# A change to a kernel

A Trainium2 kernel in raw Bass. Each change is traced through the code before it is run; then its result is given, and at the end why.

## The inputs

From the reference program:

~~~python
D_MODEL = 2048
BATCH = 1
SEQ = 256
DEPTH = 1
CHUNK = 64
N_MEM = 256
N_BRANCH = 3
D_CONV = D_MODEL // 2
CONV_WIDTH = 31
ATTN_HEAD_DIM = 64
D_ATTN = D_MODEL // 2
N_ATTN_HEADS = D_ATTN // ATTN_HEAD_DIM
LEFT_CHUNKS = 8
BAND = LEFT_CHUNKS + 1
MAX_REL = 256
N_MEM_HEADS = 4
D_MEM = D_MODEL // 2
MEM_HEAD_DIM = D_MEM // N_MEM_HEADS
D_FF = ((8 * D_MODEL // 3 + 255) // 256) * 256
FFN_CONV_WIDTH = 3
D_IN = 2 * D_CONV + 3 * D_ATTN + D_MEM + N_BRANCH * D_MODEL
SPLITS = (2 * D_CONV, 2 * D_CONV + 3 * D_ATTN, 2 * D_CONV + 3 * D_ATTN + D_MEM)
EPS = 1e-6
NEG_INF = -1e30
HEAD_DIM = 64
N_MIXERS = 4
HEADS_PER_MIXER = 8
GROUP_WIDTH = HEADS_PER_MIXER * HEAD_DIM
MIX_WIDTH = N_MIXERS * GROUP_WIDTH
N_HEADS_TOTAL = N_MIXERS * HEADS_PER_MIXER
SCALE = HEAD_DIM ** -0.5
REL_BUCKETS = 32
REL_MAX_DIST = 2048
DILATED_CONFIGS = ((128, 1), (512, 4), (2048, 16))
SWA_WINDOW = 128
SWA_KV_HEADS = 2
MOBA_BLOCK = 256
MOBA_TOPK = 3
NSA_KV_HEADS = 2
NSA_CMP_BLOCK = 32
def setup_inputs(seed=0):
    out = dict(first_inputs(seed))
    for name, value in second_inputs(seed + 1).items():
        if name != "x":
            out[name + "_2"] = value
    return out
def setup_inputs(seed=0):
    import zlib
    import numpy as np
    out = dict(_drawn_inputs(seed))
    spreads = {}
    factors = {'mem_norm_g': 7.987,
     'gate_b': 2.787,
     'conv_b': 2.804,
     'conv_ln_b': 5.496,
     'rel_bias': 4.691,
     'ffn_conv_b': 2.709,
     'norm1_g_2': 8.0,
     'norm2_g_2': 3.362,
     'nsa_pe_k_2': 8.0,
     'nsa_cmp_w1_k_2': 2.932,
     'nsa_cmp_w2_k_2': 2.779,
     'sinks_2': 64.0,
     'mix_norm_g_2': 8.0,
     'final_g_2': 7.968}
    for name, (base, spread) in spreads.items():
        noise = np.random.default_rng([zlib.crc32(name.encode()), seed]).standard_normal(out[name].shape)
        drawn = base * np.exp(spread * noise) if base else spread * noise
        out[name] = __import__('jax').numpy.asarray(drawn.astype(out[name].dtype))
    for name, factor in factors.items():
        out[name] = (out[name] * factor).astype(out[name].dtype)
    return out
~~~

## The kernel

This version passes the check below. Parts that the changes do not touch are left out, as marked.

~~~python
from contextlib import ExitStack, contextmanager
import numpy as np
import concourse.bass as bass
from concourse import mybir
F32 = mybir.dt.float32
F32R = mybir.dt.float32r
U32 = mybir.dt.uint32
ALU = mybir.AluOpType
ACT = mybir.ActivationFunctionType
AX = mybir.AxisListType
P = 128
S = 256
D = 2048
DC = D // P
# ... lines 15 to 21 left out
NE = 16
EPS = 1e-6
# ... lines 24 to 201 left out
NORMS = [("mem", 16), ("x", 16), ("lnmean", 8), ("lnvar", 8), ("ffn", 16), ("final", 16),
         ("norm1", 16), ("mixb", 4), ("mixd", 4), ("mixa", 4), ("mixc", 4), ("norm2", 16), ("final2", 16)]
NORM_AT = {n: k for k, (n, _) in enumerate(NORMS)}
FAST = ["ffn", "norm1", "norm2"]
PRE_AT, _at = {}, 0
for _name, _n in NORMS:
    PRE_AT[_name] = _at
    _at += 0 if _name in ["mem", "lnmean", "final"] + FAST else _n
RUN = ["mem", "x", "ffn", "final", "norm2", "final2"]
GROUPS = {n: 3 if n in RUN else 0 if n in ("lnmean", "norm1") else k // 4 for n, k in NORMS}
SQ_AT, _at = {}, 0
for _name, _ in NORMS:
    SQ_AT[_name] = _at
    _at += GROUPS[_name]
ROOTS = ["mem", "x", "lnvar", "ffn", "norm1", "final", "mixb", "mixd", "mixa", "mixc", "norm2", "final2"]
ROOT_AT = {n: k for k, n in enumerate(ROOTS)}
SPLITS = [("mem", 16), ("x", 16), ("oa", 8), ("om", 8), ("cv", 8), ("merged", 16), ("ffn", 16),
          ("norm1", 16), ("mixb", 4), ("mixd", 4), ("mixa", 4), ("mixc", 4), ("norm2", 16)]
SPLIT_AT, _at = {}, 0
for _name, _n in SPLITS:
    SPLIT_AT[_name] = (_at, _n)
    _at += _n
def split_end(name):
# ... lines 225 to 231 stand in the diff
          cmpmask_d, tab_d, sinks_d, rbias_d, router_d, gd_d, w2_d, pe_d, grp_d, tri_d, out, fbias_d):
    with ExitStack() as ctx:
        def sb(name, shape, dt=F32):
            return ctx.enter_context(nc.sbuf_tensor(name, shape, dt))
# ... lines 236 to 252 left out
        ones = sb("ones", [P, P])
        ident = sb("ident", [P, P])
        small = sb("small", [P, 912])
        rstd = sb("rstd", [P, S])
# ... lines 257 to 266 left out
        psS = psY[:, 0:2, :]
        psP = psY[:, 2, :]
        psO = psY[:, 3, :]
        psN = psO[:, 0:S]
        psF = psY[:, 2, 0:S]
        psM = psO[:, S:2 * S]
# ... lines 273 to 275 left out
        L = {n: sem(f"loaded_{n}") for n in
             ("par", "par_mem", "mem0", "mem1", "mem2", "mem3", "x", "x_again", "ident", "tables", "sinks", "cmp", "gd", "router", "crow")}
        names = ["ones_set", "squares_ready", "sums_part", "variance_ready", "std_ready", "normed_ready",
                 "act_hi_ready", "act_lo_ready", "scores_ready", "max_ready", "exp_ready", "recip_ready",
                 "probs_ready", "probs_transposed", "probs_copied", "pv_ready", "head_out", "centered",
                 "conv_in", "conv_done", "dve_step", "merged_ready", "taps_done",
# ... lines 282 to 288 stand in the diff
                 "gate_lower", "gate_whole", "up_lower", "scattered", "scatter_added", "output_stored", "final_ready", "masks_set", "c_act",
                 "mean_sums", "lanes_added", "ffn_lower", "ffn_y", "gates_half", "lower_copied", "lower_pairs", "gated_product", "gate_done", "glu_done", "wo_added", "pool_step", "last_squares", "gain_squares", "gain_lanes",
                 "gain_last_squares", "gain_sums", "rstd_ready", "normed_pairs", "tail_chunk",
                 "carried", "pre_ready", "rstd_columns", "rstd_columns_copied", "conv_lane", "centred_lane", "first_hi", "first_lo"]
        W = {n: sem(n) for n in names}
# ... lines 294 to 302 left out
        def chunks(a, n):
            return pool[:, a:a + n, :]
        def flat(a, n):
            return pool[:, a:a + n, :].rearrange("p c s -> p (c s)")
        X, MEMX, KM, VM = 0, 16, 32, 40
        QM, Q, CV = 48, 56, 64
        K, V = 16, 24
        SQ = 64
# ... lines 311 to 313 left out
        B0, B1, B2 = 0, 16, 32
        H = 32
        ADA, CROW = (0, 8, 62), 52
        US, YS, HF = 20, 25, 48
# ... lines 318 to 334 stand in the diff
        def one(name, src, c):
            return cv[:, c, :] if name in ("cv", "lnvar") else pool[:, src + c, :]
        us = flat(US, 5)[:, 0:4 * (S + 2)].rearrange("p (c s) -> p c s", c=4)
        _cols = [0]
# ... lines 339 to 350 left out
        aff = col(2 * NE)
        w8, m8, g8 = col(8), col(16), col(16)
        score, emask, picked = col(2 * NE), col(2 * NE), col(2 * NE)
        pair, gi2, one_hot, gid, best = col(8), col(2), col(8), col(4), col(4)
        cw, cw_big, cw_sum, in_group, rank8, rank, key = col(8), col(8), col(2), col(8), col(8), col(2), col(6)
        cs = col(12)
        rcol = col(2)
# ... lines 358 to 363 left out
        def _(sp):
# ... lines 365 to 393 left out
            for g in range(4):
                sp.dma_start(chunks(MEMX + 4 * g, 4), mem_d[:, 4 * g:4 * g + 4, :]).then_inc(L[f"mem{g}"], 16)
# ... lines 396 to 437 left out
            sp.wait_ge(W["group_ids"], 1)
# ... lines 439 to 463 left out
            for p in range(8):
                sp.wait_ge(W["final_ready"], p + 1)
                sp.dma_start(out[:, 2 * p:2 * p + 2, :], chunks(PRE + 2 * p, 2)).then_inc(W["output_stored"], 16)
            sp.wait_ge(W["output_stored"], 128)
        @block.scalar
        def _(act):
            def split(t):
# ... lines 471 to 474 left out
                nc.scalar.activation(w_hi[:, t.k % SPL, :], raw[:, t.k % RAW, :], ACT.Copy).then_inc(hi_done, 1)
# ... lines 476 to 517 left out
            def square(name, g, src, sq=SQ):
                at = SQ_AT[name] + g
                wait(act, W["sums_part"], at - 1)
                nc.scalar.activation(chunks(sq + 4 * (at % 2), 4), (cv[:, 4 * g:4 * g + 4, :] if name == "lnvar" else chunks(src + 4 * g, 4)),
                                     ACT.Square).then_inc(W["squares_ready"], 1)
            def group_squares(name, g, src, sq):
                if g == 0:
                    wait(act, W["sums_part"], SQ_AT[name])
                if g == 2:
                    act.wait_ge(W["lanes_added"], 3 * RUN.index(name) + 1)
                nc.scalar.activation(chunks(sq + 4 * (g % 2), 4), chunks(src + 4 * g, 4), ACT.Square)\
                    .then_inc(W["squares_ready"], 1)
            def last_square(name, c, src, sq):
                if c == 0:
                    act.wait_ge(W["lanes_added"], 3 * RUN.index(name) + 2)
                nc.scalar.activation(pool[:, sq + 4 + c, :], pool[:, src + 12 + c, :], ACT.Square)\
                    .then_inc(W["last_squares"], 1)
            def gain_square(g, c):
                if c == 0 and g > 1:
                    act.wait_ge(W["gain_lanes"], g - 1)
                ins = nc.scalar.activation(pool[:, GAIN_SQ + 4 * (g % 2) + c, :], pool[:, H + 4 * g + c, :], ACT.Square,
                                           scale=pc("final_norm_g", 4 * g + c))
                if g == 3:
                    ins.then_inc(W["gain_last_squares"], 1)
# ... lines 542 to 551 stand in the diff
                    nc.scalar.activation(a_hi[:, c:c + 2, :], chunks(src + c, 2), ACT.Copy).then_inc(W["act_hi_ready"], 2)
            def hi_shifted(name, src, bias, part=range(DC)):
                for c in part:
                    pair_waits(name, c)
                    nc.scalar.activation(a_hi[:, c, :], pool[:, src + c, :], ACT.Identity, bias=bias[:, c:c + 1])\
                        .then_inc(W["act_hi_ready"], 1)
            def std(name):
                act.wait_ge(W["variance_ready"], NORM_AT[name] + 1)
                nc.scalar.activation(var[:, :], var[:, :], ACT.Sqrt).then_inc(W["std_ready"], 1)
            def hi(name, src, dst, bias=None, pre=None, part=None):
                for c in range(SPLIT_AT[name][1]) if part is None else part:
                    if pre:
                        act.wait_ge(W["normed_ready"], PRE_AT[pre] + c + 1)
                    nc.scalar.activation(a_hi[:, dst + c, :], one(name, src, c), ACT.Identity,
                                         bias=zero if bias is None else bias[:, c:c + 1])\
                        .then_inc(W["act_hi_ready"], 1)
            def attend(units, at, scratch, ticks=None):
                n = len(units)
                for u in range(n + 3) if ticks is None else ticks:
# ... lines 571 to 579 left out
                    if u < n:
                        unit, slot = units[u], (at + u) % 2
                        act.wait_ge(W["max_ready"], at + u + 1)
                        for qt in range(2):
# ... lines 584 to 589 left out
                            if unit["kind"] == "sink":
                                h = unit["head"]
                                last = nc.scalar.activation(esink[:, j:j + 1], nmx[:, j:j + 1], ACT.Exp,
                                                            bias=sinks[:, h:h + 1])
# ... lines 594 to 613 left out
            act.dma_start(ident[:, :], ident_d).then_inc(L["ident"], 16)
            split(Tile(2))
            for k in range(HC):
# ... lines 617 to 620 left out
                if k == 1:
                    act.dma_start(chunks(X, DC), x_d).then_inc(L["x"], 16)
# ... lines 623 to 654 left out
            for n in range(2 * HC):
# ... lines 656 to 660 left out
                nc.scalar.activation(pool[:, GLU + n % 4, :], lower_sums(t), ACT.Copy).then_inc(W["lower_copied"], 1)
# ... lines 662 to 666 left out
            def gate_sigmoid(n):
                t = Tile(BASE["gates"] + n)
                act.wait_ge(emptied["D"], t.emptied("D"))
                nc.scalar.activation(pool[:, gate_slot(n), :], pool[:, gate_slot(n), :], ACT.Sigmoid,
                                     bias=pc("gate_b", n)).then_inc(W["gate_done"], 1)
            act.wait_ge(W["conv_in"], 2 + HC)
            for n in range(3 * DC):
# ... lines 674 to 680 left out
                nc.scalar.activation(pool[:, gate_slot(n), :], lower_sums(t), ACT.Copy).then_inc(W["lower_copied"], 1)
# ... lines 682 to 705 left out
            for k in range(HC):
                lower_pair("ym", k)
                if k == 1:
                    std("lnvar")
                    for c in range(HC):
                        act.wait_ge(W["normed_ready"], PRE_AT["lnvar"] + c + 1)
                        nc.scalar.activation(cv[:, c, :], cv[:, c, :], ACT.Silu,
                                             bias=pc("ln_b", c)).then_inc(W["cv_silu"], 1)
# ... lines 714 to 728 left out
            for k in range(DC):
# ... lines 730 to 735 left out
                nc.scalar.activation(pool[:, PRE + k, :], pool[:, H + k, :], ACT.Identity, bias=zero,
                                     scale=pc("ffn_norm_g", k)).then_inc(W["pre_ready"], 1)
# ... lines 738 to 740 left out
            def up_lower(t, k, g, half):
                act.wait_ge(W["pairs_read"], 4 * g + (2 * half + k // 2 + 1))
                act.wait_ge(used, (t + k).count())
                nc.scalar.activation(us[:, k, 2:2 + S], psT[:, (t + k).k % 2, S:2 * S], ACT.Copy).then_inc(W["ffn_lower"], 1)
            def up_last_tap(t, k, g, half):
                f = 8 * g + (4 * half + k)
                act.wait_ge(emptied["D"], (t + k).emptied("D"))
                nc.scalar.activation(pool[:, YS + k, :], us[:, k, 2:2 + S], ACT.Identity, scale=pc("fconv_w", 2 * 88 + f),
                                     bias=pc("fconv_b", f)).then_inc(W["ffn_y"], 1)
# ... lines 750 to 752 left out
            def hidden_hi(t, g):
                act.wait_ge(W["pairs_read"], 4 * g + 6)
                act.wait_ge(used, t.count())
                nc.scalar.activation(h_hi[:, :, :], chunks(HF, 4), ACT.Copy).then_inc(W["hidden_hi"], 1)
            def ffn_groups():
# ... lines 758 to 793 left out
                nc.scalar.activation(h_hi[:, 3, :], pool[:, HF + 3, :], ACT.Copy).then_inc(W["hidden_hi"], 1)
# ... lines 795 to 818 left out
            act.wait_ge(W["variance_ready"], NORM_AT["norm1"] + 1)
            nc.scalar.activation(pool[:, VAR2, :], pool[:, VAR2, :], ACT.Sqrt, bias=zero, scale=1.0 / D)\
                .then_inc(W["std_ready"], 1)
# ... lines 822 to 830 left out
            nc.scalar.activation(hflat[:, 0:384], flat(GDRAW, 2)[:, 0:384], ACT.Copy).then_inc(W["gd_hi"], 1)
            def mix_squares(m):
                name = "mix" + m
                act.wait_ge(W["sums_part"], SQ_AT[name])
# ... lines 835 to 837 left out
            def mix_hi(m):
# ... lines 839 to 841 left out
                for c in range(4):
                    act.wait_ge(W["normed_ready"], PRE_AT[name] + c + 1)
                    dst = h_hi[:, c, :] if m == "b" else a_hi[:, 4 * "dac".index(m) + c, :]
                    nc.scalar.activation(dst, pool[:, q + c, :], ACT.Copy).then_inc(W["act_hi_ready"], 1)
            def cmp_hi(r):
# ... lines 847 to 849 left out
                nc.scalar.activation(hflat[:, 512:992], flat(KP, 2)[:, 0:480], ACT.Copy).then_inc(W["cmp_hi"], 1)
            for n, (kind, dest, x) in enumerate(SECOND):
# ... lines 852 to 867 left out
                if n == 8:
                    act.wait_ge(W["gd_sums"], 1)
                    nc.scalar.activation(pool[0:24, GSIG, :], psO[0:24, 0:S], ACT.Sigmoid).then_inc(W["gd_sigmoid"], 1)
# ... lines 871 to 878 left out
                elif kind == "rows":
                    act.wait_ge(used, t.count())
                    sums = psT[:, SLOT2[n], 0:S]
                    if dest - K2 in SECOND_KEYS:
                        nc.scalar.activation(pool[:, dest, :], sums, ACT.Identity, bias=zero, scale=upper_half)
                        nc.scalar.activation(pool[:, SECOND_KEYS[dest - K2], :], sums, ACT.Identity, bias=zero,
                                             scale=lower_half).then_inc(emptied["A"], 1)
                    else:
                        nc.scalar.activation(pool[:, dest, :], sums, ACT.Copy, scale=x).then_inc(emptied["A"], 1)
# ... lines 888 to 893 left out
            for g in range(4):
                if g < 3:
                    act.wait_ge(emptied["D"], OWN[:BASE["moe"] - 3 + g].count("D"))
                    group_squares("norm2", g, H, SQ)
                for c in range(4 * g, 4 * g + 4):
                    if g == 3:
                        if c < 15:
                            act.wait_ge(W["tail_chunk"], 3 + c - 11)
                        else:
                            act.wait_ge(emptied["D"], OWN[:BASE["moe"]].count("D"))
# ... lines 904 to 913 stand in the diff
            def token_copies(part):
                for n in part:
                    act.wait_ge(W["tokens_turned"], n + 1)
                    nc.scalar.activation(flat(XT + 8 * (n % 2) + 2 * (n // 2), 2),
                                         psT[:, n % 4 // 2, 512 * (n % 2):512 * (n % 2) + 512], ACT.Copy)\
# ... lines 919 to 925 stand in the diff
            token_copies(range(2, 4))
            hi_shifted("norm2", PRE2, mod[:, 48:64], range(12, DC))
            token_copies(range(4, 6))
            t = Tile(BASE["moe"])
            wait(act, used, (t + -SPL).count())
            for p in range(4):
# ... lines 932 to 935 left out
                nc.scalar.activation(w_hi[:, t.k % SPL, 512 * p:512 * p + 512], raw[:, t.k % RAW, 512 * p:512 * p + 512],
                                     ACT.Copy).then_inc(W["expert_hi"] if p < 3 else hi_done, 1)
# ... lines 938 to 941 left out
            pairs = psS.rearrange("p a b -> p (a b)")
            nc.scalar.activation(pt_r[:, :, :].rearrange("p c s -> p (c s)"), pairs[:, 0:3 * S], ACT.Copy)
            nc.scalar.activation(cs, pairs[:, 3 * S:3 * S + 12], ACT.Copy).then_inc(W["perms_copied"], 1)
# ... lines 945 to 980 left out
            def window_hi(s, part):
                n = P if s < 3 else HT
                for b in part:
                    act.wait_ge(W["gathered"], 4 * GATHERED_AS[s] - 3 + b)
                    src = psY[:, b, :] if s == 3 else psT[:, 0, 512 * (b % 2):512 * (b % 2) + 512]
                    nc.scalar.activation(xw_hi[:, 4 * b:4 * b + 4, 0:n],
                                         src.rearrange("p (c t) -> p c t", c=4)[:, :, 0:n],
                                         ACT.Copy).then_inc(W["window_hi"], 1)
            def group_sums(e, n):
                act.wait_ge(used, down_at(e) + n + 1)
                nc.scalar.activation(flat(YS2 + 2 * n, 2), psY[:, n, :], ACT.Copy).then_inc(W["group_out"], 1)
# ... lines 992 to 1041 left out
            def final_gain(c):
                nc.scalar.activation(pool[:, PRE + c, :], pool[:, H + c, :], ACT.Identity, bias=zero,
                                     scale=pc("final2_g", c)).then_inc(W["pre_ready"], 1)
# ... lines 1045 to 1068 left out
        def _(pe):
            def idle_products(n, into=None):
                for _ in range(n):
                    nc.tensor.matmul(psS[:, 1, 0:P] if into is None else into, ones[:, :], ones[:, :],
                                     start=True, stop=True)
# ... lines 1074 to 1209 left out
            def norm_part(name, g, sq=SQ, into=psN):
# ... lines 1211 to 1215 left out
                last.then_inc(W["sums_part"], 1)
            def run_lane(name, lane, into=psN, start=True):
                wait(pe, W["variance_ready"], NORM_AT[name])
                pe.wait_ge(W["lanes_added"], 3 * RUN.index(name) + 3)
                nc.tensor.matmul(into, ones[:, :], pool[:, lane, :], start=start, stop=False)
            def run_last(name, c, sq, into=psN):
                pe.wait_ge(W["last_squares"], 4 * RUN.index(name) + c + 1)
                last = nc.tensor.matmul(into, ones[:, :], pool[:, sq + 4 + c, :], start=False,
                                        stop=c == 3 and name not in ("final", "final2"))
                if c == 3 and name != "final2":
                    last.then_inc(W["sums_part"], 3)
# ... lines 1227 to 1230 left out
            def norm(name, sq=SQ, into=psN):
                wait(pe, W["variance_ready"], NORM_AT[name])
# ... lines 1233 to 1310 left out
            for k in range(4, HC):
                feature_major(Tile(BASE["km"] + k))
                if k == 6:
                    pe.wait_ge(L["ident"], 16)
                    pe.wait_ge(W["rstd_ready"], 1)
# ... lines 1316 to 1330 left out
            pe.wait_ge(W["variance_ready"], 2)
# ... lines 1332 to 1355 left out
            nc.tensor.matmul(psN, ones[:, :], var[:, :], start=True, stop=True).then_inc(W["mean_sums"], 1)
            for k in range(4, HC):
                half_width(Tile(BASE["ya"] + k), 0)
            for k in range(HC):
                half_width(Tile(BASE["ym"] + k), 8, None if k else "om")
                if k == 1:
                    pe.wait_ge(W["variance_ready"], NORM_AT["lnvar"])
                    pe.wait_ge(W["centred_lane"], 1)
                    nc.tensor.matmul(psN, ones[:, :], pool[:, SQLN, :], start=True, stop=True).then_inc(W["sums_part"], 2)
# ... lines 1365 to 1379 left out
            def ffn_groups():
# ... lines 1381 to 1428 left out
                wait(pe, W["variance_ready"], NORM_AT["final"])
                for c in range(4):
                    if c == 3:
                        pe.wait_ge(W["lanes_added"], 3 * RUN.index("final") + 3)
# ... lines 1433 to 1449 left out
            def narrow_turned(n, src):
                for tt in range(2):
                    last = nc.tensor.transpose(psO[:, S + tt * n:S + tt * n + n], pool[0:n, src, tt * P:tt * P + P],
                                               ident[0:n, 0:n])
                return last
# ... lines 1455 to 1527 left out
            def second_ticks(n, half):
                for m in "bdac":
                    if n == MIX_STEP[m] + 1 and half == 0:
                        pe.wait_ge(W["variance_ready"], NORM_AT["mix" + m] + 1)
# ... lines 1532 to 1535 left out
            def mix_sums(m):
# ... lines 1537 to 1539 left out
                pe.wait_ge(W["variance_ready"], NORM_AT[name])
                pe.wait_ge(W["squares_ready"], SQ_AT[name] + 1)
                for c in range(4):
                    last = nc.tensor.matmul(psM, ones[:, :], pool[:, SQM + c, :], start=c == 0, stop=c == 3)
                last.then_inc(W["sums_part"], 1)
            for n in range(len(SECOND)):
# ... lines 1546 to 1553 left out
                if n == 7:
                    pe.wait_ge(W["gd_lo"], 1)
                    pe.wait_ge(W["variance_ready"], NORM_AT["norm1"] + 1)
                    narrow(24).then_inc(W["gd_sums"], 1)
                if n == 9:
                    pe.wait_ge(W["gd_sigmoid"], 1)
                    narrow_turned(24, GSIG).then_inc(W["gd_turned"], 1)
# ... lines 1561 to 1565 left out
            def logits(part):
                for c in part:
                    if c < 12:
                        pe.wait_ge(emptied["D"], OWN[:BASE["moe"] - 3 + c // 4].count("D"))
                    elif c < 15:
# ... lines 1571 to 1601 stand in the diff
                tt = n % 2
                for c in range(4):
                    dst = psT[:, n % 4 // 2, 512 * (n % 2) + P * c:512 * (n % 2) + P * c + P]
                    ch = 4 * (n // 2) + c
                    chunk_split("norm2", ch)
# ... lines 1607 to 1612 stand in the diff
                pe.wait_ge(W["one_hot"], 1)
                pe.wait_ge(L["router"], 32)
                tri = flat(TRI, 1)[:, P:2 * P]
                nc.tensor.matmul(psP[:, 0:4], ones[:, :], one_hot[:, 0:4], start=True, stop=False)
                nc.tensor.matmul(psP[:, 0:4], ones[:, :], one_hot[:, 4:8], start=False, stop=True)
                nc.tensor.matmul(psP[:, 4:8], tri, one_hot[:, 0:4], start=True, stop=True)
                nc.tensor.matmul(psP[:, 8:12], ones[:, :], one_hot[:, 0:4], start=True, stop=False)
# ... lines 1620 to 1628 stand in the diff
                for s in range(3):
                    for tt in range(2):
                        nc.tensor.transpose(pairs[:, s * S + tt * P:s * S + tt * P + P],
                                            pool[:, PERM + s, tt * P:tt * P + P], ident[:, :])
# ... lines 1633 to 1719 left out
            def window_down(e, n):
# ... lines 1721 to 1728 left out
                for c in range(4):
# ... lines 1730 to 1732 left out
                    first, end = opens(e) and c == 0, closes(e) and c == 3
# ... lines 1734 to 1840 left out
            wait(pe, W["variance_ready"], NORM_AT["final2"])
            pe.wait_ge(W["lanes_added"], 3 * RUN.index("final2") + 2)
# ... lines 1843 to 1845 left out
            pe.wait_ge(W["lanes_added"], 3 * RUN.index("final2") + 3)
            for c in range(2):
                last = nc.tensor.matmul(psF, ones[:, :], pool[:, HF + c, :], start=False, stop=c == 1)
            last.then_inc(W["sums_part"], 3)
        @block.vector
        def _(dve):
            step = Tally(W["dve_step"])
            def link(ins):
                dve.wait_ge(step.sem, step.add(ins))
# ... lines 1855 to 1868 left out
            def root(name, width, src=psN):
                m = NORM_AT[name]
                dve.wait_ge(W["sums_part"], SQ_AT[name] + GROUPS[name])
                nc.vector.tensor_scalar(var[:, :], src, 1.0 / width, EPS, ALU.mult, ALU.add)\
                    .then_inc(W["variance_ready"], 1)
                dve.wait_ge(W["std_ready"], m + (1 if m < NORM_AT["lnmean"] else 0))
                nc.vector.reciprocal(rstd[:, :], var[:, :]).then_inc(W["rstd_ready"], 1)
                dve.wait_ge(W["rstd_ready"], ROOT_AT[name] + 1)
            def root_both():
                dve.wait_ge(W["gain_sums"], 1)
                nc.vector.tensor_scalar(var[:, :], psN, 1.0 / D, EPS, ALU.mult, ALU.add)\
                    .then_inc(W["variance_ready"], 1)
                dve.wait_ge(W["variance_ready"], NORM_AT["final"] + 1)
                nc.vector.scalar_tensor_tensor(pool[:, VAR2, :], var[:, :], EPS * D, psM, ALU.mult, ALU.add)\
                    .then_inc(W["variance_ready"], 1)
                dve.wait_ge(W["std_ready"], NORM_AT["final"])
                nc.vector.reciprocal(pool[:, RSTD2, :], pool[:, VAR2, :]).then_inc(W["rstd_ready"], 1)
                dve.wait_ge(W["rstd_ready"], ROOT_AT["norm1"] + 1)
            def by_pairs(name, src, rows, bias=None):
                def scaled(p):
                    pair = chunks(src + 2 * p, 2)
                    nc.vector.tensor_tensor(pair, pair, rows.unsqueeze(1).to_broadcast([P, 2, S]), ALU.mult)\
                        .then_inc(W["normed_pairs"], 1)
# ... lines 1892 to 1902 left out
            def normed(name, src, dst, gain, part=None):
                for c in range(dict(NORMS)[name]) if part is None else part:
                    nc.vector.scalar_tensor_tensor(one(name, dst, c), one(name, src, c), gain[:, c:c + 1],
                                                   rstd[:, :], ALU.mult, ALU.mult).then_inc(W["normed_ready"], 1)
# ... lines 1907 to 1977 left out
            nc.vector.memset(ones[:, :], 1.0).then_inc(W["ones_set"], 1)
# ... lines 1979 to 2000 left out
                    nc.vector.tensor_copy(pool[:, KM + k, :], psT[:, t.k % 2, 0:S]).then_inc(emptied["D"], 1)
# ... lines 2002 to 2019 left out
            for k in range(HC):
# ... lines 2021 to 2026 left out
                if k == 7:
                    dve.wait_ge(W["rstd_columns"], 1)
                    nc.vector.tensor_copy(rcol, psP[:, 0:2]).then_inc(W["rstd_columns_copied"], 1)
# ... lines 2030 to 2042 left out
                nc.vector.scalar_tensor_tensor(dst, src, scale, dst, ALU.mult, ALU.add).then_inc(emptied["D"], 1)
# ... lines 2044 to 2074 left out
                nc.vector.tensor_tensor(glu, psT[:, t.k % 2, 0:S], glu, ALU.add).then_inc(emptied["D"], 1)
# ... lines 2076 to 2106 left out
                    nc.vector.tensor_tensor(gate, psT[:, t.k % 2, 0:S], gate, ALU.add).then_inc(emptied["D"], 1)
# ... lines 2108 to 2118 left out
                    nc.vector.tensor_tensor(whole, halves[:, :, 0, :], whole, ALU.add).then_inc(emptied["D"], 1)
# ... lines 2120 to 2131 left out
            nc.vector.tensor_scalar(rstd[:, :], psN, 1.0 / HALF, None, ALU.mult).then_inc(W["variance_ready"], 1)
            dve.wait_ge(W["variance_ready"], NORM_AT["lnmean"] + 1)
# ... lines 2134 to 2157 left out
                    nc.vector.tensor_tensor(h, psT[:, t.k % 2, 0:S], h, ALU.add).then_inc(emptied["D"], 1)
# ... lines 2159 to 2161 left out
            dve.wait_ge(W["pre_ready"], 16)
# ... lines 2163 to 2183 left out
                nc.vector.tensor_tensor(u, psT[:, (t + k).k % 2, 0:S], u, ALU.add).then_inc(emptied["D"], 1)
# ... lines 2185 to 2198 left out
                nc.vector.tensor_tensor(a, psT[:, (t + k).k % 2, :], a, ALU.add).then_inc(emptied["D"], 1)
# ... lines 2200 to 2323 left out
                nc.vector.tensor_copy(c_x, psT[0:2 * NCMP, SLOT2[n], 0:P]).then_inc(emptied["D"], 1)
# ... lines 2325 to 2332 left out
            def gelu_copied(r):
                dve.wait_ge(W["cmp_gelu_turned"], r + 1)
                nc.vector.tensor_copy(c_gt, psP[:, P:P + 2 * NCMP]).then_inc(W["cmp_gelu_copied"], 1)
            def cmp_ready(r):
# ... lines 2337 to 2341 left out
                else:
                    ins = nc.vector.tensor_copy(values_c[0:NCMP, :], psP[0:NCMP, 0:P])
# ... lines 2344 to 2347 left out
            def mix_variance(m):
                name = "mix" + m
                dve.wait_ge(W["sums_part"], SQ_AT[name] + 1)
                nc.vector.tensor_scalar(var[:, :], psM, 2.0 / HALF, EPS, ALU.mult, ALU.add)\
                    .then_inc(W["variance_ready"], 1)
            def mix_normed(m):
                name, q = "mix" + m, Q2 + MIX_Q[m]
                dve.wait_ge(W["std_ready"], NORM_AT[name])
                nc.vector.reciprocal(rstd[:, :], var[:, :]).then_inc(W["rstd_ready"], 1)
                dve.wait_ge(W["rstd_ready"], ROOT_AT[name] + 1)
                normed(name, q, q, pc("mix2_g", MIX_Q[m], 4))
            def mix_lo(m):
                name, q = "mix" + m, Q2 + MIX_Q[m]
                for c in range(4):
                    dve.wait_ge(W["act_hi_ready"], SPLIT_AT[name][0] + c + 1)
                    hi_c, lo_c = (h_hi[:, c, :], h_lo[:, c, :]) if m == "b" else \
                        (a_hi[:, 4 * "dac".index(m) + c, :], a_lo[:, 4 * "dac".index(m) + c, :])
                    nc.vector.tensor_tensor(lo_c, pool[:, q + c, :], hi_c.bitcast(F32), ALU.subtract)\
                        .then_inc(W["act_lo_ready"], 1)
            def router_parts():
                dve.wait_ge(L["router"], 32)
# ... lines 2369 to 2377 stand in the diff
                for m in "bdac":
                    if n == MIX_STEP[m] + 1:
                        mix_variance(m)
                if t.k + AHEAD < BASE["moe"]:
# ... lines 2382 to 2388 left out
                if n == 11:
                    dve.wait_ge(W["std_ready"], NORM_AT["norm1"])
                    nc.vector.reciprocal(rstd[:, :], var[:, :]).then_inc(W["rstd_ready"], 1)
                    dve.wait_ge(W["rstd_ready"], ROOT_AT["final"] + 1)
                if 18 <= n < 34:
                    c = n - 18
                    nc.vector.scalar_tensor_tensor(pool[:, H + c, :], pool[:, H + c, :], pc("final_norm_g", c), rstd[:, :],
                                                   ALU.mult, ALU.mult).then_inc(W["carried"], 1)
                if kind == "out":
                    dve.wait_ge(used, t.count())
                    dve.wait_ge(W["carried"], 16)
                    for c in range(4 * x, 4 * x + 4):
                        h = pool[:, H + c, :]
# ... lines 2402 to 2428 left out
                elif n == 9:
                    dve.wait_ge(W["gd_turned"], 1)
                    nc.vector.tensor_copy(gd, psO[:, S:S + 48]).then_inc(W["gd_ready"], 1)
                    dve.wait_ge(L["sinks"], 16 * SMALL_LOADS)
# ... lines 2433 to 2447 stand in the diff
                pair = chunks(PRE2 + 2 * p, 2)
                nc.vector.tensor_tensor(pair, pair, rows.unsqueeze(1).to_broadcast([P, 2, S]), ALU.mult)\
                    .then_inc(W["normed_pairs"], 1)
            def pair_lo(p):
                act_lo("norm2", PRE2, 0, bias=mod[:, 48:64], part=range(2 * p, 2 * p + 2))
            pair_scaled(0)
# ... lines 2454 to 2467 stand in the diff
                return x.unsqueeze(2).to_broadcast([P, 2, n])
            def per_row(x, n):
                return x.unsqueeze(1).to_broadcast([P, 2, n])
            def first_tile():
# ... lines 2472 to 2488 left out
            link(nc.vector.tensor_tensor(by_tile(score), by_tile(aff), per_row(rb, NE), ALU.add))
# ... lines 2490 to 2495 left out
            link(nc.vector.tensor_tensor(by_tile(pair), sums[:, :, 0, :], sums[:, :, 1, :], ALU.max))
            link(nc.vector.tensor_tensor(by_tile(g8)[:, :, 0:4], by_tile(g8)[:, :, 0:4], by_tile(pair), ALU.max))
            ranked(by_tile(g8))
            link(nc.vector.tensor_copy(gi2, idx[:, :, 0]))
            nc.vector.tensor_tensor(by_tile(one_hot), per_row(iota[:, 0:4], 4), per_tile(gi2, 4), ALU.is_equal)\
                .then_inc(W["one_hot"], 1)
            link(nc.vector.tensor_tensor(by_tile(emask), per_row(grp, NE), per_tile(gi2, NE), ALU.is_equal))
            link(nc.vector.tensor_tensor(score, score, emask, ALU.mult))
            pair_lo(2)
            dve.wait_ge(W["group_counts"], 1)
            link(nc.vector.scalar_tensor_tensor(w8[:, 0:4], psP[:, 0:4], 4.0, iota[:, 0:4], ALU.mult, ALU.subtract))
            link(nc.vector.max(m8[:, 0:8], w8))
# ... lines 2508 to 2515 stand in the diff
                                         gi2.unsqueeze(1).to_broadcast([P, 4, 2]), ALU.is_equal))
            nc.vector.reduce_sum(rank, by_tile(rank8), AX.X)
            link(nc.vector.tensor_scalar(emask, emask, -NEG, NEG, ALU.mult, ALU.add))
            nc.vector.scalar_tensor_tensor(key.rearrange("p (s t) -> p s t", t=2), rank.unsqueeze(1).to_broadcast([P, 3, 2]),
# ... lines 2520 to 2527 left out
            link(nc.vector.tensor_tensor(picked, picked, aff, ALU.mult))
            link(nc.vector.reduce_sum(by_tile(cw), picked.rearrange("p (t g e) -> p t e g", t=2, e=4), AX.X))
            link(nc.vector.reduce_sum(cw_sum, by_tile(cw), AX.X))
            link(nc.vector.reciprocal(cw_sum, cw_sum))
# ... lines 2532 to 2534 left out
            for s in range(3):
                for tt in range(2):
                    slots = pool[:, PERM + s, tt * P:tt * P + P]
                    numbers = flat(TRI, 1)[:, 0:P]
                    if s == 2:
                        slots = slots.rearrange("p (h t) -> p h t", h=2)
                        numbers = flat(TRI, 1)[:, 0:HT].unsqueeze(1).to_broadcast([P, 2, HT])
# ... lines 2542 to 2694 left out
            for p in range(8):
                dve.wait_ge(W["pre_ready"], 32 + 2 * p + 2)
# ... lines 2697 to 2700 left out
        def _(pl):
            def attend(units, at, scratch):
                for u, unit in enumerate(units):
                    pl.wait_ge(W["recip_ready"], at + u + 1)
# ... lines 2705 to 2711 left out
            def link(ins):
                pl.wait_ge(step.sem, step.add(ins))
            def lane_group(g, sq, lane, sem):
                b = sq + 4 * (g % 2)
                if g == 2 and LANES[sem] == "final2":
                    nc.gpsimd.tensor_tensor(chunks(b, 2), chunks(b, 2), chunks(b + 2, 2), ALU.add).then_inc(W[sem], 1)
# ... lines 2718 to 2723 left out
                pl.wait_ge(W[sem], (3 * RUN.index(LANES[sem]) if sem == "lanes_added" else 0) + g)
                nc.gpsimd.tensor_tensor(pool[:, lane, :], pool[:, lane, :], pool[:, b, :], ALU.add).then_inc(W[sem], 1)
            LANES = {}
            def lanes(name, sq, lane):
                LANES["lanes_added"] = name
                for g in range(3):
                    pl.wait_ge(W["squares_ready"], SQ_AT[name] + g + 1)
                    lane_group(g, sq, lane, "lanes_added")
            pl.dma_start(sinks, sinks_d.partition_broadcast(P)).then_inc(L["sinks"], 16)
            pl.dma_start(rb, rbias_d.partition_broadcast(P)).then_inc(L["sinks"], 16)
            pl.dma_start(grp, grp_d[:, 0:NE]).then_inc(L["sinks"], 16)
            pl.dma_start(iota, grp_d[:, NE:2 * NE]).then_inc(L["sinks"], 16)
            pl.dma_start(cm_add, cmpmask_d[:, 0:2 * NCMP]).then_inc(L["sinks"], 16)
            pl.dma_start(cm_mul, cmpmask_d[:, 2 * NCMP:4 * NCMP]).then_inc(L["sinks"], 16)
            lanes("mem", SQ, LANE)
            lanes("x", SQ, LANE)
            pl.wait_ge(W["act_lo_ready"], split_end("x"))
# ... lines 2741 to 2746 left out
            for c in range(1, HC):
                pl.wait_ge(W["conv_done"], c + 1)
                wait(pl, W["conv_lane"], c - 1)
# ... lines 2750 to 2752 left out
            for g in range(2):
                pl.wait_ge(W["squares_ready"], at + g + 1)
# ... lines 2755 to 2759 left out
            pl.wait_ge(W["merged_ready"], HC)
            pl.dma_start(chunks(H, DC), x_d).then_inc(L["x_again"], 16)
            pl.wait_ge(W["act_lo_ready"], split_end("merged"))
            pl.dma_start(flat(GDRAW, 2)[:, 0:384], gd_d).then_inc(L["gd"], 16)
            pl.dma_start(flat(CROW, 8), crow_d.partition_broadcast(P)).then_inc(L["crow"], 16)
            lanes("ffn", SQ, LANE)
            pl.wait_ge(W["ada_done"], 96)
            pl.dma_start(flat(Q2, 1)[0:32, 0:32], tab_d).then_inc(L["tables"], 16)
            pl.dma_start(flat(Q2 + 1, 2)[0:32, :], onehot_d).then_inc(L["tables"], 16)
            pl.dma_start(flat(Q2 + 3, 2)[0:32, :], maskrow_d).then_inc(L["tables"], 16)
            pl.wait_ge(W["hidden_lo"], G1)
            pl.dma_start(flat(28, 1)[:, 0:64], w2_d[0]).then_inc(L["cmp"], 16)
            pl.dma_start(flat(28, 1)[:, 64:P], w2_d[0]).then_inc(L["cmp"], 16)
            pl.dma_start(flat(28, 1)[:, P:P + 64], w2_d[1]).then_inc(L["cmp"], 16)
            for j in range(2):
                pl.dma_start(flat(29, 1)[64 * j:64 * j + 64, 0:64], pe_d).then_inc(L["cmp"], 16)
            LANES["lanes_added"] = "final"
            for g in range(3):
                pl.wait_ge(W["squares_ready"], SQ_AT["final"] + g + 1)
                lane_group(g, US, FINAL_LANE, "lanes_added")
                if g < 2:
                    pl.wait_ge(W["gain_squares"], g + 1)
                    lane_group(g, GAIN_SQ, GAIN_LANE, "gain_lanes")
            attend(SECOND_UNITS, 20, SC2)
            pl.wait_ge(W["head_out"], 52)
            pl.dma_start(flat(RRAW, 1)[:, 0:256], router_d).then_inc(L["router"], 16)
# ... lines 2786 to 2797 stand in the diff
          "tab", "sinks", "rbias", "router", "gd", "w2", "pe", "grp", "tri"]
def bucket(dist):
    dist = np.maximum(dist, 0)
    large = 16 + (np.log(np.maximum(dist, 1).astype(np.float32) / np.float32(16))
                  / np.float32(np.log(2048 / 16)) * np.float32(16)).astype(np.int32)
    return np.where(dist < 16, dist, np.minimum(large, 31))
def constants():
# ... lines 2805 to 2815 left out
    return dict(onehot=onehot, maskrow=maskrow, ident=np.eye(P, dtype=np.float32),
                cmpmask=cmpmask.astype(np.float32), grp=grp.astype(np.float32),
                tri=np.concatenate([np.tile(np.arange(1, P + 1), (P, 1)), np.triu(np.ones((P, P)), 1)], axis=1)
# ... lines 2819 to 2917 left out
~~~

## The check

Each version is built for the chip and then run in the instruction-level simulator with its race detector on. The run must end, and the outputs must be finite and agree with the reference within bounds. A version can fail by a data race, a semaphore race, a deadlock, NaN or inf, wrong values, a read of memory that it has not written, or a refusal by the build. The simulator fills memory that was never written with NaN and refuses most reads of bytes that still belong to an earlier tile. The race detector takes semaphore waits and drains, with what follows from them, as order. Queue order serves between TensorE's matmuls and transposes, except in the row-tile case below; on another engine it does not order a compute instruction's write after an earlier compute instruction's read, whatever the distance. It also counts as data races, when nothing orders them, two engines on one PSUM bank and 32-partition quadrant, reads included; two matmuls from different row tiles of one tiling mode into one bank and quadrant; and two Pool instructions in which different Q7 cores both read or both write the same 16 partitions, the cores being counted from each operand's start partition. A wait on an engine's compute instruction covers its earlier compute instructions. Most reads of SBUF or PSUM bytes last written under another tensor's name are refused, padding included.

## Change 1, to the kernel above

~~~diff
--- before.py
+++ after.py
@@ -225,7 +225,6 @@
     return sum(SPLIT_AT[name])
 ADA_FIRST = 6
 ADA_EACH = 9
-POOLED = 4
 def ada_place(k):
     return None if k % 4 == 3 else k - k // 4
 def build(nc, tiles, ada_tiles, x_d, mem_d, params_d, crow_d, rel_rev, onehot_d, maskrow_d, ident_d,
@@ -282,7 +281,7 @@
                  "silu_done", "pairs_read", "hidden_hi", "hidden_lo", "last_hidden_hi", "last_hidden_lo", "ada_done", "bias_rows", "bias_rows_copied",
                  "bias_rows_stored", "gd_hi", "gd_lo", "gd_sums", "gd_sigmoid", "gd_turned", "gd_ready", "cmp_in", "cmp_hi", "cmp_lo",
                  "cmp_gelu", "cmp_tanh", "cmp_gelu_turned", "cmp_gelu_copied", "cmp_out", "cmp_ready", "cv_silu", "router_ready",
-                 "router_sums", "logits_scaled", "router_sigmoid", "rstd_rows", "rstd_copied", "pairs_pooled", "one_hot", "group_counts", "group_ids", "ident_r_set",
+                 "router_sums", "logits_scaled", "router_sigmoid", "router_turned", "one_hot", "group_counts", "group_ids", "ident_r_set",
                  "tokens_turned", "tokens_copied", "perms_ready", "perms_turned", "perms_copied",
                  "expert_hi", "expert_lo", "gathered", "window_hi", "window_lo", "expert_silu", "expert_hidden",
                  "expert_turned", "expert_down", "group_out", "group_added", "rows_hi", "rows_lo",
@@ -318,17 +317,16 @@
         LANE, GAIN_SQ, FINAL_LANE, GAIN_LANE = 72, 62, 70, 71
         VAR2, RSTD2 = 16, 17
         PRE = 0
-        KP, SQM, GSIG = 30, 24, 62
+        KP, SQM, GSIG, RSIG = 30, 24, 62, 63
         GELU = 64
         SC1, SC2 = (0, 8, 12), (60, 28, 68)
         ROWS = 72
         ES, YS2, PERM, TRI = 52, 60, 68, 74
         XT = 0
-        GDRAW, RRAW, RDIAG, RSHIFT, PRE2 = 60, 60, 62, 63, 16
+        GDRAW, RRAW, RSHIFT, RSCALED, PRE2 = 60, 60, 62, 57, 16
         router_rows = flat(RRAW + 1, 1)
-        shift_part, shift_row = flat(RSHIFT, 1)[:, 0:NE], flat(RSHIFT, 1)[:, NE:2 * NE]
-        router_var = flat(RSHIFT, 1)[:, 2 * NE:2 * NE + 2]
-        psL, psC, psR = psM[:, 0:2 * NE], psS[:, 1, 0:2], psS[:, 0, 0:NE]
+        shift_part, shift_col = flat(RSCALED, 1)[:, 0:NE], flat(RSCALED + 1, 1)[0:NE, 0:1]
+        psL, psR = psP[0:NE, 0:S], psS[0:NE, 0, 0:1]
         slots = flat(CV, 11)[:, 0:(HC + 1) * (S + PAD)].rearrange("p (c s) -> p c s", c=HC + 1)
         hp = slots[:, 1:HC + 1, :]
         cv = slots[:, 0:HC, 0:S]
@@ -542,10 +540,7 @@
                 elif c == 3:
                     ins.then_inc(W["gain_squares"], 1)
             def pair_waits(name, c):
-                if name == "norm2" and c // 2 >= POOLED:
-                    act.wait_ge(W["pairs_pooled"], c // 2 - POOLED + 1)
-                else:
-                    act.wait_ge(W["normed_pairs"], 8 * FAST.index(name) + c // 2 + 1)
+                act.wait_ge(W["normed_pairs"], 8 * FAST.index(name) + c // 2 + 1)
             def hi_pairs(name, src):
                 for c in range(0, DC, 2):
                     pair_waits(name, c)
@@ -904,10 +899,7 @@
                         last_square("norm2", c - 12, H, SQ)
                     nc.scalar.activation(pool[:, PRE2 + c, :], pool[:, H + c, :], ACT.Identity, bias=zero,
                                          scale=scale2[:, c:c + 1]).then_inc(W["pre_ready"], 1)
-            act.wait_ge(W["variance_ready"], NORM_AT["norm2"] + 1)
-            nc.scalar.activation(rcol, router_var, ACT.Sqrt).then_inc(W["std_ready"], 1)
-            act.wait_ge(W["rstd_rows"], 1)
-            nc.scalar.activation(rstd[:, :], psP[:, 0:S], ACT.Copy).then_inc(W["rstd_copied"], 1)
+            std("norm2")
             act.wait_ge(used, BASE["moe"])
             nc.scalar.activation(warm_root, zero, ACT.Sigmoid)
             nc.scalar.activation(ident_r[:, :], ident[:, :], ACT.Copy).then_inc(W["ident_r_set"], 1)
@@ -919,7 +911,7 @@
                         .then_inc(W["tokens_copied"], 1)
             hi_shifted("norm2", PRE2, mod[:, 48:64], range(4))
             act.wait_ge(W["logits_scaled"], 1)
-            nc.scalar.activation(aff, aff, ACT.Sigmoid).then_inc(W["router_sigmoid"], 1)
+            nc.scalar.activation(pool[0:NE, RSIG, :], flat(RSCALED, 1)[0:NE, :], ACT.Sigmoid, bias=shift_col).then_inc(W["router_sigmoid"], 1)
             hi_shifted("norm2", PRE2, mod[:, 48:64], range(4, 8))
             token_copies(range(2))
             hi_shifted("norm2", PRE2, mod[:, 48:64], range(8, 12))
@@ -1571,31 +1563,18 @@
                         pe.wait_ge(W["tail_chunk"], 3 + c - 11)
                     else:
                         pe.wait_ge(emptied["D"], OWN[:BASE["moe"]].count("D"))
-                    for tt in range(2):
-                        last = nc.tensor.matmul(psL[:, NE * tt:NE * tt + NE], pool[:, H + c, tt * P:tt * P + P],
-                                                router_rows[:, NE * c:NE * c + NE], start=c == 0 and tt == 0, stop=c == DC - 1 and tt == 1)
-                return last
-            def column_sums(src, first, end):
-                for tt in range(2):
-                    last = nc.tensor.matmul(psC[:, tt:tt + 1], pool[:, src, tt * P:tt * P + P], ones[:, 0:1],
-                                            start=first and tt == 0, stop=end and tt == 1)
+                    last = nc.tensor.matmul(psL, router_rows[:, NE * c:NE * c + NE], pool[:, H + c, :],
+                                            start=c == 0, stop=c == DC - 1)
                 return last
             pe.wait_ge(W["router_ready"], 1)
-            pe.wait_ge(W["variance_ready"], NORM_AT["norm2"])
-            nc.tensor.matmul(psR, ones[:, :], shift_part, start=True, stop=True).then_inc(W["router_sums"], 1)
+            nc.tensor.matmul(psR, shift_part, ones[:, 0:1], start=True, stop=True).then_inc(W["router_sums"], 1)
             logits(range(2))
-            pe.wait_ge(W["lanes_added"], 3 * RUN.index("norm2") + 3)
-            column_sums(LANE, True, False)
+            run_lane("norm2", LANE)
             for c in range(4):
-                pe.wait_ge(W["last_squares"], 4 * RUN.index("norm2") + c + 1)
-                last = column_sums(SQ + 4 + c, False, c == 3)
+                run_last("norm2", c, SQ)
                 if c < 3:
                     logits([2 + c])
-            last.then_inc(W["sums_part"], 3)
-            logits(range(5, 8))
-            pe.wait_ge(W["rstd_ready"], ROOT_AT["norm2"] + 1)
-            nc.tensor.matmul(psP[:, 0:S], ones[:, :], flat(RDIAG, 1), start=True, stop=True).then_inc(W["rstd_rows"], 1)
-            logits(range(8, DC)).then_inc(W["router_sums"], 1)
+            logits(range(5, DC)).then_inc(W["router_sums"], 1)
             pe.wait_ge(W["ident_r_set"], 1)
             def turned_tokens(n):
                 wait(pe, W["tokens_copied"], n - 3)
@@ -1607,6 +1586,9 @@
                     nc.tensor.matmul(dst, a_hi[:, ch, tt * P:tt * P + P], ident_r[:, :], start=True, stop=False)
                     last = nc.tensor.matmul(dst, a_lo[:, ch, tt * P:tt * P + P], ident_r[:, :], start=False, stop=True)
                 last.then_inc(W["tokens_turned"], 1)
+            idle_products(3)
+            pe.wait_ge(W["router_sigmoid"], 1)
+            narrow_turned(NE, RSIG).then_inc(W["router_turned"], 1)
             for n in range(2):
                 turned_tokens(n)
             def group_counts():
@@ -1620,9 +1602,12 @@
                 nc.tensor.matmul(psP[:, 8:12], tri, one_hot[:, 4:8], start=False, stop=True)\
                     .then_inc(W["group_counts"], 1)
             group_counts()
-            for n in range(2, 8):
+            idle_products(8)
+            for n in range(2, 6):
                 turned_tokens(n)
-            idle_products(10)
+            idle_products(6)
+            for n in range(6, 8):
+                turned_tokens(n)
             def turned_perms():
                 pe.wait_ge(W["perms_ready"], 1)
                 pairs = psS.rearrange("p a b -> p (a b)")
@@ -2369,9 +2354,9 @@
                 raw_rows = flat(RRAW, 1).rearrange("p (c e) -> p c e", e=NE)
                 nc.vector.tensor_tensor(router_rows.rearrange("p (c e) -> p c e", e=NE), raw_rows,
                                         scale2[:, :].unsqueeze(2).to_broadcast([P, DC, NE]), ALU.mult)
-                link(nc.vector.tensor_tensor(flat(RDIAG, 1).rearrange("p (c e) -> p c e", e=NE), raw_rows,
+                link(nc.vector.tensor_tensor(flat(RSHIFT, 1).rearrange("p (c e) -> p c e", e=NE), raw_rows,
                                              mod[:, 48:64].unsqueeze(2).to_broadcast([P, DC, NE]), ALU.mult))
-                nc.vector.reduce_sum(shift_part, flat(RDIAG, 1).rearrange("p (c e) -> p e c", e=NE), AX.X)\
+                nc.vector.reduce_sum(shift_part, flat(RSHIFT, 1).rearrange("p (c e) -> p e c", e=NE), AX.X)\
                     .then_inc(W["router_ready"], 1)
             for n, (kind, what, x) in enumerate(SECOND):
                 t = Tile(BASE["two"] + n)
@@ -2433,15 +2418,8 @@
                     dve.wait_ge(W["gd_ready"], 1)
                 attend(SECOND_UNITS, 20, SC2, Q2, ticks_at(n, 1, N_UNITS + 4))
             dve.wait_ge(W["router_sums"], 1)
-            nc.vector.tensor_copy(shift_row, psR)
-            dve.wait_ge(W["sums_part"], SQ_AT["norm2"] + GROUPS["norm2"])
-            nc.vector.tensor_scalar(router_var, psC, 1.0 / D, EPS, ALU.mult, ALU.add).then_inc(W["variance_ready"], 1)
-            dve.wait_ge(W["std_ready"], NORM_AT["norm2"])
-            link(nc.vector.reciprocal(rcol, rcol))
-            nc.vector.tensor_tensor(flat(RDIAG, 1).rearrange("p (t n) -> p t n", t=2),
-                                    ident[:, :].unsqueeze(1).to_broadcast([P, 2, P]),
-                                    rcol.unsqueeze(2).to_broadcast([P, 2, P]), ALU.mult).then_inc(W["rstd_ready"], 1)
-            dve.wait_ge(W["rstd_copied"], 1)
+            nc.vector.tensor_copy(shift_col, psR)
+            root("norm2", D)
             dve.wait_ge(W["pre_ready"], 32)
             rows = rstd[:, :]
             def pair_scaled(p):
@@ -2454,14 +2432,12 @@
             pair_scaled(1)
             pair_lo(0)
             pair_scaled(2)
+            dve.wait_ge(W["router_sums"], 2)
+            nc.vector.tensor_tensor(flat(RSCALED, 1)[0:NE, :], psL, rstd[0:NE, :], ALU.mult).then_inc(W["logits_scaled"], 1)
             pair_lo(1)
-            dve.wait_ge(W["router_sums"], 2)
-            for tt in range(2):
-                ins = nc.vector.scalar_tensor_tensor(aff[:, NE * tt:NE * tt + NE], psL[:, NE * tt:NE * tt + NE],
-                                                     rcol[:, tt:tt + 1], shift_row, ALU.mult, ALU.add)
-            ins.then_inc(W["logits_scaled"], 1)
             pair_scaled(3)
-            dve.wait_ge(W["router_sigmoid"], 1)
+            dve.wait_ge(W["router_turned"], 1)
+            link(nc.vector.tensor_copy(aff, psO[:, S:S + 2 * NE]))
             def by_tile(x):
                 return x.rearrange("p (t n) -> p t n", t=2)
             def per_tile(x, n):
@@ -2508,8 +2484,11 @@
             nc.vector.max_index(idx_big[:, :], m8[:, 0:8], w8).then_inc(W["group_ids"], 1)
             dve.wait_ge(W["group_ids"], 1)
             link(nc.vector.tensor_copy(gid, idx_big[:, 0:4]))
+            pair_scaled(4)
             for p in range(3, 8):
                 pair_lo(p)
+                if p < 6:
+                    pair_scaled(p + 2)
             first_tile()
             nc.vector.tensor_tensor(rank8, psP[:, 4:12], one_hot, ALU.mult)
             link(nc.vector.tensor_tensor(in_group.rearrange("p (s t) -> p s t", t=2), gid.unsqueeze(2).to_broadcast([P, 4, 2]),
@@ -2786,12 +2765,6 @@
             pl.dma_start(flat(TRI, 1), tri_d).then_inc(L["router"], 16)
             pl.wait_ge(L["router"], 32)
             lanes("norm2", SQ, LANE)
-            pl.wait_ge(W["rstd_copied"], 1)
-            pl.wait_ge(W["pre_ready"], 32)
-            for p in range(POOLED, 8):
-                pair = chunks(PRE2 + 2 * p, 2)
-                nc.gpsimd.tensor_tensor(pair, pair, rstd[:, :].unsqueeze(1).to_broadcast([P, 2, S]), ALU.mult)\
-                    .then_inc(W["pairs_pooled"], 1)
             lanes("final2", HF, 56)
 SMALL_LOADS = 6
 INPUTS = ["tiles", "ada_tiles", "x", "mem", "params", "crow", "rel_rev", "onehot", "maskrow", "ident", "cmpmask",
~~~

### Trace

1. The hunks, in order.
 - `POOLED` is removed.
 - Semaphores `rstd_rows`, `rstd_copied`, `pairs_pooled` go; `router_turned` arrives.
 - The pool map gains `RSIG` 63 and `RSCALED` 57, moves `RSHIFT` to 62, and drops `RDIAG`. `psL` becomes `psP[0:16, 0:256]` (psY bank 2), `psR` becomes `psS[0:16, 0, 0:1]` (bank 0), and `psC` goes.
 - `pair_waits` uses `normed_pairs` for all chunks.
 - ScalarE calls `std("norm2")` and no longer copies rstd rows. Its sigmoid goes from slot 57 to slot 63 with bias `shift_col`.
 - TensorE computes logits with experts on partitions, sums norm2 into `psN` (bank 3), turns RSIG into `psO[:, 256:288]`, and gets idle products in bank 1.
 - `router_parts` uses slot 62 as scratch and slot 57 for `shift_part`.
 - VectorE calls `root("norm2", D)`, scales the logits, copies `aff`, and does pairs 4 to 7 itself.
 - Pool drops its pair loop.

2. Semaphore values for the norm. `NORM_AT["norm2"]` is 11 and `RUN.index` is 4. `run_lane` waits for `lanes_added` 15, and `run_last` for `last_squares` 17 to 20. At c == 3 it adds 3 to `sums_part`, which equals `GROUPS["norm2"]` = 3, so root's wait is met exactly by the last sum. ScalarE's `std` waits for `variance_ready` 12, which root's `tensor_scalar` supplies. Root then waits for `std_ready` 11: 12 norms up to norm2, less lnmean. The removed code waited for the same number. `rstd_ready` is awaited at `ROOT_AT` 10 + 1 = 11, one increment as before.

3. Does root overwrite `rstd` or `var` while an earlier VectorE read is open? The `carried` instructions read `rstd`. The reciprocal follows the `std_ready` wait, which follows ScalarE's wait on `variance_ready`, raised by a VectorE instruction later than those reads; that wait covers them. The earlier reads of `var` by `mix_normed` are closed by its `rstd_ready` waits.

4. PSUM bank 2. `logits(range(2))` now writes `psP` early, where the old code first wrote it after `rstd_ready`. Who read `psP` last? The compressed-key copies such as `nc.vector.tensor_copy(c_gt, psP[...])` are on VectorE before `router_ready`. Attention's own use is in lines left out. However, `router_parts` waits for `L["router"]` 32, and Pool starts that load after `pl.wait_ge(W["head_out"], 52)`, meaning all 20 + 32 head outputs are written. `pe.wait_ge(W["router_ready"], 1)` therefore puts every unit's reads before the first logits product.

5. Accumulation groups. The logits open with `start` at c = 0 in bank 2 and close at c = 15. `psN` opens with `run_lane` in bank 3 and closes at `run_last` c = 3. `psR` is a single product in bank 0. The Trainium skill's PSUM page says a first matmul clears bits only in its own bank and the quadrants it writes, so the interleaving of banks 2 and 3 loses nothing. `run_lane` waits for `variance_ready` 11, so mixc's read of `psM` in bank 3 is done.

6. Bank sharing between engines. VectorE reads `psR` in bank 0 while TensorE works in banks 2 and 3. VectorE reads `psN` in bank 3 while `logits(range(5, DC))` writes bank 2. The next writer of bank 3 is `narrow_turned`, behind `router_sigmoid`, behind `logits_scaled`, which is later on VectorE than root's read. VectorE reads `psL` only after `router_sums` 2. `group_counts` writes bank 2 after `router_sigmoid`, so that read is over. The `aff` copy reads bank 3 while tokens go to `psT`; the counts use bank 2 and the idle products `psS[:, 1, 0:P]`. No overlap appears.

7. Values. `psL[e, s]` is the sum over c of `router_rows` transposed times H, 16 by 256. Multiplied by `rstd[0:16, :]`, every partition of which holds the row for all tokens because the stationary operand is ones, it gives the old scaled logit. `psR[e, 0]` sums `shift_part[p, e]` over p. The sigmoid adds it as a [16, 1] bias. The transposes give `psO[:, 256 + 16*tt + e]`, the layout `by_tile(aff)` expects. The operands are legal: the multiply has one PSUM and one SBUF input, both at partition 0; the transpose takes `ident[0:16, 0:16]`, as the 24-row one did.

8. Slots 57, 58, 62, 63. `shift_part` fills 57 after the router load, so attention's operands there would be dead; their exact map is left out. `CROW` 52 to 59 belongs to the earlier ada phase. Does the RSCALED write strike `shift_part` while TensorE reads it? VectorE waited for `router_sums` 1, then 2. Is `shift_col` visible to ScalarE? Its write precedes the instruction that raises `logits_scaled`. Slot 62 as scratch has a `link` before the reduce, and 61 and 60 are untouched. Slot 63 is written by ScalarE after that chain. `final2`'s lane is 56, beside 57 and not on it. `YS2` (60 to 67) is written only after expert products that follow the turned transposes.

9. Deadlock, run by hand. VectorE: scaled 0, 1 (`normed_pairs` 17, 18), lo 0, scaled 2 (19), logits scaled, lo 1, scaled 3 (20), then waits for `router_turned`. ScalarE: hi 0 to 3 need 17 and 18; sigmoid needs `logits_scaled`. TensorE: `ident_r_set` comes before these on ScalarE, then `router_sigmoid`, then the turn. No engine needs anything behind its own wait.

10. Middle trips. ScalarE's hi 4 to 7 need 19 and 20, already given. Token copies 0 and 1 need lo 0 and 1, done. VectorE's lo 2 needs hi 4 and 5, then `group_counts`, which TensorE gives after tokens 0 and 1. `pair_scaled(4)` gives 21. p = 3: lo 3 needs hi 6 and 7, then scaled 5 (22). p = 4: lo 4 needs hi 8 and 9, which need 21. Then scaled 6 (23).

11. Last trips. p = 5: lo 5 needs hi 10 and 11, which need 22; then scaled 7 (24). p = 6: lo 6 needs hi 12 and 13, behind token copies 2 and 3, which need lo 2 and 3 (chunks 4 to 7), done. `range(12, DC)` needs 23 and 24, given before lo 6. The chain ends. Each lo read of a scaled pair is ordered by `act_hi_ready`, itself behind `normed_pairs`.

12. Removed waits. `pl.wait_ge(W["rstd_copied"], 1)` and its `pre_ready` wait guarded only the Pool pairs. VectorE keeps `dve.wait_ge(W["pre_ready"], 32)` before scaling. `lanes("final2")` waits for its own squares. `aff` is written under `link`, so `score` reads it in order.

13. Weighing: no fault follows from the printed lines. The riskiest new accesses are the early logits in bank 2, closed by `router_ready` behind `head_out` 52, and slots 57 and 58, whose earlier tenants are partly unseen. The forecast is that the version passes.

Verdict before the run: it passes the check (chance of passing: 88 in 100).

### Result

The version passed the check. It also gave the right result on a Trainium2 chip.

## Why change 1 passed

A near version failed with a data race:

~~~text
RaceCondition: Single-core race (core 0)
WRITE(pool) without proper synchronization with prior op READ(pool) which is Pool instruction #215, but this WRITE is only synchronized with Pool instructions through #211.
Prior Instruction I-22942 :  PL TensorTensor wait:S[pool_step]>=28 out=[dt.float32@pool_set+18432:[[19200, 128], [1, 256]]] in=[dt.float32@pool_set+16384:[[19200, 128], [1, 256]], dt.float32@pool_set+16640:[[19200, 128], [1, 256]]] op=AluOpType.add  update:S[lanes_added]++1
[cut]
~~~

From that version to this one:

~~~diff
--- before.py
+++ after.py
@@ -324,5 +324,5 @@
         ES, YS2, PERM, TRI = 52, 60, 68, 74
         XT = 0
-        GDRAW, RRAW, RSHIFT, RSCALED, PRE2 = 60, 60, 62, 64, 16
+        GDRAW, RRAW, RSHIFT, RSCALED, PRE2 = 60, 60, 62, 57, 16
         router_rows = flat(RRAW + 1, 1)
         shift_part, shift_col = flat(RSCALED, 1)[:, 0:NE], flat(RSCALED + 1, 1)[0:NE, 0:1]
~~~

The riskiest choice is where `shift_part`, `shift_col` and the scaled logits live, because the first two can exist while norm2's squares are being summed. Those squares use `SQ` = 64 to 71, and Pool folds them into `LANE` = 72. The line `GDRAW, RRAW, RSHIFT, RSCALED, PRE2 = 60, 60, 62, 57, 16` puts the router data in slots 57 and 58, outside both. It also clears `lanes("final2", HF, 56)`, which uses 48 to 55 and lane 56.

The near version had `RSCALED` = 64. The message's reads at 16384 and 16640 are slots 64 and 65 (256 words each), and its output at 18432 is slot 72: the first group's fold, with `lanes_added` as its update. The message does not name the writer. It is likely `nc.vector.reduce_sum(shift_part, ...)` in `router_parts`, into slot 64, which comes after the wait for `L["router"]` 32. Nothing there orders it after Pool's fold of norm2. The overlap would also let squares and router data overwrite each other (not run separately).

The rule, from the check's text and the message, is that a write must be ordered after another engine's earlier read of the same bytes. At 57 the two uses share no bytes, so no wait is needed. The later `psL` multiply comes after `root("norm2", D)`, which waits for the whole sum.

The trace in hindsight. The forecast was right. Steps 2 and 9 to 11 carry the counts: `lanes_added` 15, `last_squares` 17 to 20, `variance_ready` 12, `rstd_ready` 11, `normed_pairs` 17 to 24, all recounted the same. Step 8 came nearest to the deciding place: it set 57 and 58 against `CROW` and lane 56, but never against `LANE` 72 or `SQ` 64 to 71, the neighbour that the near version struck. It and step 4 also leaned on left-out attention lines; for slots 57 and 58 and bank 2 the simulator run found no conflict, and the chip run gave the right result.

To carry over. When a change gives scratch data a slot in a shared pool, list the slots that other engines read or write during its whole life, such as square buffers and lane sums, and confirm that they are disjoint or that a wait orders them.
